# A change to a kernel

A Trainium2 kernel in Tile for eight cores. Each change is traced through the code before it is run; then its result is given, and at the end why.

## The inputs

From the reference program:

~~~python
D_MODEL = 1024
BATCH = 1
SEQ = 1024
DEPTH = 1
GRID_W = 64
CTX_LEN = 256
RET_HEADS = 8
RET_DK = 64
RET_DV = 64
RET_W = RET_HEADS * RET_DK
RET_VW = RET_HEADS * RET_DV
RET_CHUNK = 128
NA_HEADS = 8
NA_DH = 64
NA_W = NA_HEADS * NA_DH
NA_WIN_H = 8
NA_WIN_W = 16
D_FF = 4 * D_MODEL
ROPE_BASE = 10000.0
EPS = 1e-6
NEG_INF = -1e30
IN_COLS = 2 * RET_W + 2 * RET_VW + 3 * NA_W + 2 * D_MODEL
SPLIT_AT = (RET_W, 2 * RET_W, 2 * RET_W + RET_VW, 2 * RET_W + 2 * RET_VW,
            2 * RET_W + 2 * RET_VW + NA_W, 2 * RET_W + 2 * RET_VW + 2 * NA_W,
            2 * RET_W + 2 * RET_VW + 3 * NA_W)
kernel_name = 'hybrid_retention_natten_dit_block'
_drawn_inputs = setup_float32
def setup_float32(seed: int = 0) -> dict:
    key = jax.random.key(0)
    ks = jax.random.split(key, 18)
    def nrm(k, shape, s):
        return jax.random.normal(k, shape, jnp.float32) * s
    base_logit = jnp.asarray(np.log(2.0 ** (5 + np.arange(RET_HEADS)) - 1.0), jnp.float32)
    return {
        'x': nrm(ks[0], (BATCH, SEQ, D_MODEL), 1.0),
        'c': nrm(ks[1], (BATCH, D_MODEL), 1.0),
        'ctx': nrm(ks[2], (BATCH, CTX_LEN, D_MODEL), 1.0),
        'c_ctx': nrm(ks[3], (D_MODEL,), 1.0),
        'w_ada': nrm(ks[4], (DEPTH, D_MODEL, 6 * D_MODEL), 0.5 * D_MODEL ** -0.5),
        'b_ada': nrm(ks[5], (DEPTH, 6 * D_MODEL), 0.02),
        'norm_pre_mix': 1.0 + nrm(ks[6], (DEPTH, D_MODEL), 0.02),
        'norm_post_mix': 1.0 + nrm(ks[7], (DEPTH, D_MODEL), 0.02),
        'norm_pre_ffn': 1.0 + nrm(ks[8], (DEPTH, D_MODEL), 0.02),
        'norm_post_ffn': 1.0 + nrm(ks[9], (DEPTH, D_MODEL), 0.02),
        'w_in': nrm(ks[10], (DEPTH, D_MODEL, IN_COLS), D_MODEL ** -0.5),
        'ret_decay_logit': base_logit[None, None, :] + nrm(ks[11], (DEPTH, 2, RET_HEADS), 0.05),
        'w_ret_out': nrm(ks[12], (DEPTH, RET_VW, D_MODEL), RET_VW ** -0.5),
        'na_rpb': nrm(ks[13], (DEPTH, NA_HEADS, 2 * NA_WIN_H - 1, 2 * NA_WIN_W - 1), 0.02),
        'w_na_out': nrm(ks[14], (DEPTH, NA_W, D_MODEL), NA_W ** -0.5),
        'w_o': nrm(ks[15], (DEPTH, D_MODEL, D_MODEL), D_MODEL ** -0.5),
        'w_ff1': nrm(ks[16], (DEPTH, D_MODEL, D_FF), D_MODEL ** -0.5),
        'w_ff2': nrm(ks[17], (DEPTH, D_FF, D_MODEL), D_FF ** -0.5),
    }
def setup_float32(seed=0):
    import zlib
    import numpy as np
    out = dict(_drawn_inputs(seed))
    spreads = {}
    factors = {'norm_pre_mix': 4.958,
     'norm_post_mix': 22.74,
     'norm_pre_ffn': 30.889,
     'norm_post_ffn': 32.518,
     'na_rpb': 30.199}
    for name, (base, spread) in spreads.items():
        noise = np.random.default_rng([zlib.crc32(name.encode()), seed]).standard_normal(out[name].shape)
        drawn = base * np.exp(spread * noise) if base else spread * noise
        out[name] = __import__('jax').numpy.asarray(drawn.astype(out[name].dtype))
    for name, factor in factors.items():
        out[name] = (out[name] * factor).astype(out[name].dtype)
    return out
def setup_inputs():
    return {k: jnp.asarray(v).astype(jnp.bfloat16) for k, v in setup_float32(0).items()}
~~~

## The kernel

This version passes the check below. Parts that the changes do not touch are left out, as marked.

~~~python
import numpy as np
import ml_dtypes
import concourse.bass as bass
from concourse import mybir
from concourse.libnrt import PhysicalAddress, get_dma_mask_from_physical, logical_to_physical_core_id
BF = mybir.dt.bfloat16
F32 = mybir.dt.float32
ACTF = mybir.ActivationFunctionType
ALU = mybir.AluOpType
AX = mybir.AxisListType
GROUPS = [list(range(8))]
P = 128
BIG = 1e30
OFF = {
    "rbs": 51200,
    "ycat": 57856,
# ... lines 17 to 24 left out
    "wc": 31744,
    "w1_4": 32768,
    "wgf": 36864,
    "nbi": 40960,
    "w1_5": 40960,
    "nbe0": 42752,
    "nbe1": 44288,
    "nbe6": 45824,
    "nbe7": 47360,
# ... lines 34 to 42 stand in the diff
    "rt": 57856,
    "nb": 59904,
    "v1": 61952,
# ... lines 46 to 51 stand in the diff
    "x1": 67584,
    "kst": 67584,
    "x2": 69632,
    "tk": 16384,
    "x3": 71680,
    "x4": 73728,
    "w2_01": 73728,
    "qk": 74752,
    "x5": 75776,
    "kw": 77824,
    "x6": 77824,
    "qT": 79872,
    "x7": 79872,
    "qfb": 81920,
    "c0": 81920,
    "w2_02": 81920,
    "kT": 83968,
    "c1": 83968,
    "wada1": 86016,
    "gs": 86016,
    "wada2": 90112,
    "w2_03": 90112,
    "w2_10": 98304,
    "xT": 98304,
    "w2_11": 106496,
    "w2_12": 114688,
    "w7": 114688,
    "wg": 122880,
    "w2_13": 122880,
    "xcT": 126976,
# ... lines 82 to 102 left out
def _tables():
# ... lines 104 to 117 left out
    jr = np.stack([127 - idx, idx], 1).astype(np.float32)
    cr = np.stack([255 - idx, idx, 127 - idx, idx + 128], 1).astype(np.float32)
# ... lines 120 to 123 left out
    cm = np.where(ok, 0.0, BIG).astype(np.float32)
    cf = np.concatenate([A, B, E, jr, cr, cm], 1).astype(np.float32)
    return np.eye(P).astype(ml_dtypes.bfloat16), cb, cf, sel
def kernel(tc, ins, outs):
# ... lines 128 to 137 left out
    w_ada = ins["w_ada"][0].rearrange("(k p) f -> p k f", p=P)
    out = outs[0][0]
    pid = nc.sync.partition_id()
    sync_dep = mybir.DependencyInfo(mybir.DependencyClass.Sync, mybir.DependencyReason.DATA)
    def after(dma, inst):
        tc.add_manual_dep(dma.ins, inst.ins.name, sync_dep, reason="pace")
# ... lines 144 to 150 left out
    ):
        def T(name, shape, dt):
            return mp.tile(shape, dt, name=name, offset=OFF[name])
        def big():
            return pp.tile([P, 1024], F32, name="big", tag="big")
        def mm():
            return pp.tile([P, 512], F32, name="mm", tag="mm")
        def tp():
            return pp.tile([P, 8, P], BF, name="tp", tag="tp")
        def flat(ap):
            return ap.rearrange("p a b -> p (a b)")
        cb = p.tile([P, cb_np.shape[1]], BF, name="cb")
        cf = p.tile([P, cf_np.shape[1]], F32, name="cf")
        identt = p.tile([P, P], BF, name="ident")
        ident = identt[:]
        cosd = cb[:, 0:512].rearrange("p (t h) -> p t h", h=64)
        sind = cb[:, 512:1024].rearrange("p (t h) -> p t h", h=64)
        tA, tB, tE = cf[:, 0:128], cf[:, 128:256], cf[:, 256:384]
        jr, cr, cm = cf[:, 384:386], cf[:, 386:390], cf[:, 390:454]
        ag1 = p.tile([P, 8, 4], F32, name="ag1")
        m2 = p.tile([P, 8, 4], F32, name="m2")
        G = p.tile([P, 8, 256], BF, name="G")
        yT = p.tile([P, 8, P], BF, name="yT")
        cc_cm = tc.collective(replica_groups=GROUPS, shared_outs=[ag1[:], m2[:], G[:], yT[:]], sems=4)
        cc = cc_cm.__enter__()
        def send(i, dst, src, **kw):
            return cc.remote_dma_broadcast_einops(dst, src, remote_sem=cc.sems[i], **kw)
# ... lines 178 to 180 left out
        v1b = T("v1b", [24, P], BF)
        lg = p.tile([P, 2], BF, name="lg")
        rp = T("rp", [16, P], BF)
        ones = p.tile([P, P], BF, name="ones")
        nc.gpsimd.memset(ones[:], 1.0)
        nc.gpsimd.memset(rp[:], 0.0)
        neghalf = p.tile([P, 8], F32, name="neghalf")
        nc.gpsimd.memset(neghalf[:], -0.5)
        nc.sync.dma_start(out=v1[0:8, :], in_=ins["c"][0].rearrange("(k p) -> k p", p=P))
        nc.scalar.dma_start(out=identt[:], in_=id_d[:])
        nc.sync.dma_start(out=v1[8:16, :], in_=ins["c_ctx"].rearrange("(k p) -> k p", p=P))
        xt = []
        def loadx(i, eng=nc.sync):
            t = T(f"x{i}" if i < 8 else f"c{i - 8}", [P, 1024], BF)
            eng.dma_start(out=t[:], in_=x[i * P:(i + 1) * P, :] if i < 8 else ins["ctx"][0][(i - 8) * P:(i - 7) * P, :])
            xt.append(t)
        loadx(0, nc.scalar)
# ... lines 198 to 213 stand in the diff
        loadw(6, 3)
        def spin(n, w=512):
            d = big()
            for _ in range(n):
                nc.tensor.matmul(d[:, 0:w], lhsT=ones[:], rhs=ones[:].unsqueeze(1).to_broadcast([P, w // P, P]), start=True, stop=True)
        ssx = p.tile([P, 10], F32, name="ssx")
        rsx = p.tile([P, 10], F32, name="rsx")
        xT = T("xT", [P, 8, 1024], BF)
        xcT = T("xcT", [P, 8, 256], BF)
        def xprep(i):
            pt = tp()
            for b in range(8):
                nc.tensor.transpose(pt[:, b, :], xt[i][:, b * P:(b + 1) * P], ident)
            nc.vector.tensor_copy(xT[:, :, i * P:(i + 1) * P] if i < 8 else xcT[:, :, (i - 8) * P:(i - 7) * P], pt[:])
        def stats(i):
            sq = wk.tile([P, 1024], BF, name="sq", tag="sq")
            nc.scalar.activation(out=sq[:], in_=xt[i][:], func=ACTF.Square, scale=1.0 / 32, accum_out=ssx[:, i:i + 1])
            nc.gpsimd.tensor_scalar(out=rsx[:, i:i + 1], in0=ssx[:, i:i + 1], scalar1=1e-6, scalar2=None, op0=ALU.add)
            nc.gpsimd.tensor_tensor(out=rsx[:, i:i + 1], in0=rsx[:, i:i + 1], in1=neghalf[:, 0:1], op=ALU.pow)
        warm = p.tile([P, 1], F32, name="warm")
        nc.scalar.activation(out=warm[:], in_=ones[:, 0:1], func=ACTF.Tanh)
        spin(4)
        pv = tp()
        nc.tensor.transpose(pv[:, 0, 0:16], v1[:], ident[0:16, 0:16])
# ... lines 238 to 240 left out
        nc.scalar.activation(out=th[:], in_=vc[:, 0:16], func=ACTF.Tanh, scale=0.5)
        nc.vector.tensor_scalar(out=th[:], in0=th[:], scalar1=0.5, scalar2=0.5, op0=ALU.mult, op1=ALU.add)
        sil = p.tile([P, 16], F32, name="sil")
        nc.vector.tensor_tensor(out=sil[:], in0=th[:], in1=vc[:, 0:16], op=ALU.mult)
        sl = p.tile([P, 4, 8], BF, name="sl")
        silv = sil[:].rearrange("p (l k) -> p l k", l=2)
        nc.vector.tensor_copy(sl[:, 0:2, :], silv)
        nc.vector.tensor_tensor(out=sl[:, 2:4, :], in0=silv, in1=sl[:, 0:2, :], op=ALU.subtract)
        xprep(0)
        lf = p.tile([P, 2], F32, name="lf")
        ax = p.tile([P, 2], F32, name="ax")
        u = p.tile([P, 2], F32, name="u")
        nc.scalar.activation(out=ax[:], in_=lg[:], func=ACTF.Abs)
        nc.scalar.activation(out=u[:], in_=ax[:], func=ACTF.Exp, scale=-1.0)
        nc.vector.tensor_scalar(out=u[:], in0=u[:], scalar1=1.0, scalar2=None, op0=ALU.add)
        nc.scalar.activation(out=ax[:], in_=u[:], func=ACTF.Ln)
        nc.vector.tensor_scalar(out=lf[:], in0=lg[:], scalar1=0.0, scalar2=None, op0=ALU.min)
        nc.scalar.activation(out=warm[:], in_=ones[:, 0:1], func=ACTF.Tanh)
        pa = mm()
        for j in range(2):
            for k in range(8):
                nc.tensor.matmul(pa[:, 4 * j:4 * j + 4], lhsT=wada1[:, k, j * P:(j + 1) * P], rhs=sl[:, :, k], start=(k == 0), stop=(k == 7))
# ... lines 263 to 266 left out
        am_ = nc.vector.tensor_tensor(out=am[:], in0=pav[:, :, 0:2], in1=pav[:, :, 2:4], op=ALU.add)
        n_ = send(0, ag1[:], flat(am[:]), repeat="R p c -> S p R c")
        recv(0, n_, ag1[:])
        xprep(1)
        pv = tp()
        nc.tensor.transpose(pv[:, 0, 0:24], v1b[:], ident[0:24, 0:24])
        nc.vector.tensor_copy(vc[:, 16:40], pv[:, 0, 0:24])
        spin(2)
# ... lines 275 to 281 stand in the diff
        dmask = p.tile([P, P], BF, name="dmask")
        qdec = p.tile([P, P], BF, name="qdec")
        g128 = p.tile([P, 1], F32, name="g128")
        kd = p.tile([P, 6], F32, name="kd")
        kde = p.tile([P, 6], F32, name="kde")
        nc.vector.memset(ln8[:], float(-np.log(8.0)))
        nc.vector.tensor_tensor(out=lf[:], in0=lf[:], in1=ax[:], op=ALU.subtract)
        nc.vector.tensor_copy(lv[0:64, :], lf[0:64, 0:1])
        nc.vector.tensor_copy(lv[64:128, :], lf[64:128, 1:2])
        for i in range(4, 6):
            loadx(i)
        loadw(0, 4)
        loadw(1, 5)
        nc.sync.dma_start(out=cb[:], in_=cb_d[:])
        for i in range(6, 10):
            loadx(i)
        sel = T("D", [20, 10, P], BF)
# ... lines 299 to 317 stand in the diff
        w2 = {}
        pace = []
        def paced(dma):
            if len(pace) > 1:
                after(dma, pace[-2])
            pace.append(dma)
            return dma
# ... lines 325 to 327 left out
        def loadw2(n, q):
            w2[n, q] = T(f"w2_{n}{q}", [P, 8, 512], BF)
            return paced(nc.sync.dma_start(out=w2[n, q][:], in_=w2v[:, q * 8:q * 8 + 8, n * 512:(n + 1) * 512]))
        wm = T("wm", [P, 8, 1024], BF)
        paced(nc.sync.dma_start(out=wm[0:64], in_=ins["w_ret_out"][0].rearrange("(h p) f -> p h f", p=64)))
        paced(nc.sync.dma_start(out=wm[64:128], in_=ins["w_na_out"][0].rearrange("(h p) f -> p h f", p=64)))
        wo = T("wo", [P, 8, 1024], BF)
        wov = ins["w_o"][0].rearrange("(k p) f -> p k f", p=P)
        for i in range(2):
            paced(nc.sync.dma_start(out=wo[:, 4 * i:4 * i + 4, :], in_=wov[:, 4 * i:4 * i + 4, :]))
        xown = p.tile([P, 1024], BF, name="xown")
        nc.sync.dma_start(out=xown[:], in_=x[bass.ds(pid * P, P), :])
        for i in range(2):
            loadw1(i)
        tk = T("tk", [P, 8, 5, 64], BF)
        wf = T("wf", [P, 8, 7, 64], BF)
        wc = T("wc", [P, 8, 5, 64], BF)
        wgf = T("wgf", [P, 8, 256], BF)
        bb = p.tile([P, 320], BF, name="bb")
        def tokproj(t):
            ps = mm()
            for k in range(8):
                nc.tensor.matmul(ps[:, 0:320], lhsT=xT[:, k, t * P:(t + 1) * P], rhs=flat(wf[:, k, 2:7, :]), start=(k == 0), stop=(k == 7))
            nc.vector.scalar_tensor_tensor(out=flat(tk[:, t]), in0=ps[:, 0:320], scalar=rsx[:, t:t + 1], in1=bb[:], op0=ALU.mult, op1=ALU.add)
# ... lines 352 to 354 left out
        sg = p.tile([P, 8, 64], BF, name="sg")
        tg = wk.tile([P, 8, 64], BF, name="tg", tag="gp")
        qk = T("qk", [P, 8, 3, 64], BF)
        kw = T("kw", [P, 8, 2, 64], BF)
        def rope(hf):
            s = slice(hf * 4, hf * 4 + 4)
            sw = wk.tile([P, 4, 2, 64], BF, name="sw", tag="sw")
# ... lines 362 to 364 left out
            nc.vector.tensor_tensor(out=qk[:, s, 0:2], in0=tk[:, s, 0:4:3, :], in1=cosd[:, s].unsqueeze(2).to_broadcast([P, 4, 2, 64]), op=ALU.mult)
            nc.vector.tensor_tensor(out=qk[:, s, 0:2], in0=qk[:, s, 0:2], in1=sw[:], op=ALU.add)
            nc.scalar.copy(out=qk[:, s, 2], in_=qk[:, s, 1])
        def qkproj(n):
            w = 512 if n < 2 else 256
            ps = mm()
            for k in range(8):
                nc.tensor.matmul(ps[:, 0:w], lhsT=flat((wf if n < 2 else wc)[:, k, 0:2, :]),
                                 rhs=xT[:, k, n * 512:(n + 1) * 512] if n < 2 else xcT[:, k, :], start=(k == 0), stop=(k == 7))
            tt = wk.tile([P, 512], F32, name="tt", tag="sb")
            nc.vector.tensor_tensor(out=tt[:, 0:w], in0=ps[:, 0:w], in1=rbs[:, n * 512:n * 512 + w], op=ALU.mult)
            kd_ = kst[:, n * 512:(n + 1) * 512] if n < 2 else kcst[:]
            l = n // 2
            nc.scalar.activation(out=kd_[64:128], in_=tt[64:128, 0:w], func=ACTF.Identity, bias=bt[64:128, l:l + 1])
            if n < 2:
                s = slice(n * 512, (n + 1) * 512)
                nc.scalar.activation(out=qst[0:64, s], in_=tt[0:64, :], func=ACTF.Identity, scale=-0.125, bias=bq[:, 0:1])
                nc.gpsimd.tensor_copy(qst[64:128, s], qst[0:64, s])
            nc.vector.scalar_tensor_tensor(out=kd_[0:64], in0=tt[64:128, 0:w], scalar=bt[64:128, l:l + 1], in1=kd_[64:128], op0=ALU.add, op1=ALU.subtract)
# ... lines 384 to 386 left out
        def row_rstd():
            nc.vector.tensor_copy(rhl[:, 0, :], rsx[:])
            nc.vector.tensor_tensor(out=rhl[:, 1, :], in0=rsx[:], in1=rhl[:, 0, :], op=ALU.subtract)
            prs = tp()
            nc.tensor.transpose(prs[0:20, 0, :], flat(rhl[:]), ident)
            nc.vector.tensor_copy(rsT[:], prs[0:20, 0, :])
        def row_bcast():
            rb = [big(), big()]
            for t in range(10):
                nc.tensor.matmul(rb[t // 8][:, t % 8 * P:(t % 8 + 1) * P], lhsT=sel[:, t, :], rhs=rsT[:], start=True, stop=True)
            nc.scalar.copy(out=rbs[:, 0:1024], in_=rb[0][:])
            nc.scalar.copy(out=rbs[:, 1024:1280], in_=rb[1][:, 0:256])
        m1 = p.tile([P, 2, 16], F32, name="m1")
        amul = p.tile([P, 2, 8], F32, name="amul")
        shb = p.tile([P, 2, 8], BF, name="shb")
        nc.vector.tensor_tensor(out=m1[:].rearrange("p l g -> p g l"), in0=ag1[:].rearrange("p r (j l) -> p (r j) l", l=2),
# ... lines 403 to 442 stand in the diff
        bt = p.tile([P, 2], F32, name="bt")
        nc.vector.tensor_copy(bt[:], pbt[:, 0:2])
# ... lines 445 to 518 stand in the diff
            k0 = P * (0 if t < 2 else (4 if t >= 6 else t - 2))
            nl = 512 if edge else 640
            w = nl + 256
            q_ = qst[:, t * P:(t + 1) * P]
            S = big()
            nc.tensor.matmul(S[:, 0:512], lhsT=q_, rhs=kst[:, k0:k0 + 512], start=True, stop=True)
            if not edge:
                nc.tensor.matmul(S[:, 512:640], lhsT=q_, rhs=kst[:, k0 + 512:k0 + 640], start=True, stop=True)
            nc.tensor.matmul(S[:, nl:w], lhsT=q_, rhs=kcst[:], start=True, stop=True)
            sb = wk.tile([P, 896], F32, name="sb", tag="sb")
            mn = wk.tile([P, 1], F32, name="mn", tag="mn", bufs=4)
            nc.vector.tensor_tensor_reduce(out=sb[:, 0:w], in0=S[:, 0:w], in1=flat(nbias[t][:])[:, 0:w],
                                           scale=1.0, scalar=3e38, op0=ALU.add, op1=ALU.min, accum_out=mn[:])
            pr = wk.tile([P, 896], BF, name="pr", tag="pr")
            sm = wk.tile([P, 1], F32, name="sm", tag="sm", bufs=4)
            nc.scalar.activation(out=pr[:, 0:w], in_=sb[:, 0:w], func=ACTF.Exp, scale=-1.0, bias=mn[:, 0:1], accum_out=sm[:])
            nap[t] = (pr, sm, w // P, k0 // P)
        def na_transpose(t):
            pr, sm, nblk, base = nap[t]
            pt = tp()
            for j in range(nblk):
                nc.tensor.transpose(pt[:, j, :], pr[:, j * P:(j + 1) * P], ident)
            prT = wk.tile([P, 7, P], BF, name="prT", tag="prT")
            if t % 2 == 0:
# ... lines 543 to 558 stand in the diff
        GT = [p.tile([P, 1024], BF, name=f"gt{j}") for j in range(2)]
        dg = []
        def second_modulation():
            nc.vector.scalar_tensor_tensor(out=amul2[:], in0=m2f[:, 16:24], scalar=1.0, in1=gv[:, 8:16], op0=ALU.add, op1=ALU.mult)
            nc.vector.tensor_tensor(out=gg[:, 0, :], in0=m2f[:, 0:8], in1=gv[:, 0:8], op=ALU.mult)
            nc.vector.tensor_tensor(out=gg[:, 1, :], in0=m2f[:, 24:32], in1=gv[:, 16:24], op=ALU.mult)
# ... lines 565 to 656 stand in the diff
        nc.scalar.activation(out=sq[:], in_=xown[:], func=ACTF.Square, scale=1.0 / 32, accum_out=ssxo[:])
        nc.vector.tensor_scalar(out=ssxo[:], in0=ssxo[:], scalar1=1e-6, scalar2=None, op0=ALU.add)
# ... lines 659 to 666 stand in the diff
        cc_cm.__exit__(None, None, None)
        after(loadw1(2), y_)
        for i in range(3, 8):
            loadw1(i)
        for n, q in ((0, 0), (0, 1), (0, 2), (0, 3), (1, 0), (1, 1)):
            loadw2(n, q)
        gate_rows(0)
        gate_rows(1)
        Gf = flat(G[:])
        mt = wk.tile([P, 1024], BF, name="mt", tag="sq")
        mT = wk.tile([P, 8, P], BF, name="mT", tag="sq")
        yps = [mm(), mm()]
        def merge(q):
            s = slice(q * 256, (q + 1) * 256)
            pR = tp2()
            pN2 = tp2()
            for h in range(8):
                nc.tensor.matmul(pR[:, 0:256], lhsT=yT[0:64, h, :], rhs=wm[0:64, h, s], start=(h == 0), stop=(h == 7))
                nc.tensor.matmul(pN2[:, 0:256], lhsT=yT[64:128, h, :], rhs=wm[64:128, h, s], start=(h == 0), stop=(h == 7))
            ma = wk.tile([P, 256], BF, name="ma", tag="pr")
            nc.vector.scalar_tensor_tensor(out=ma[:], in0=Gf[:, s], scalar=1.0, in1=pR[:, 0:256], op0=ALU.add, op1=ALU.mult)
            mb = wk.tile([P, 256], BF, name="mb", tag="prT")
            nc.vector.scalar_tensor_tensor(out=mb[:], in0=Gf[:, 1024 + q * 256:1024 + (q + 1) * 256], scalar=1.0, in1=pN2[:, 0:256], op0=ALU.add, op1=ALU.mult)
            nc.vector.tensor_tensor(out=mt[:, s], in0=ma[:], in1=mb[:], op=ALU.add)
        def merge_t(q):
            pt = tp()
            for b in range(2):
                nc.tensor.transpose(pt[:, b, :], mt[:, (q * 2 + b) * P:(q * 2 + b + 1) * P], ident)
            nc.scalar.mul(mT[:, q * 2:q * 2 + 2, :], pt[:, 0:2, :], 0.5)
        def merge_o(q, ns=(0, 1)):
            for k in range(2 * q, 2 * q + 2):
                for n in ns:
                    s = slice(n * 512, (n + 1) * 512)
# ... lines 700 to 764 left out
        for q in range(8):
            ps = mm()
# ... lines 767 to 792 left out
        with tc.collective(replica_groups=GROUPS, shared_outs=[every[:]], sems=2) as cc:
# ... lines 794 to 796 left out
            for arm in tc.SwitchCoreId([mybir.EngineType.Pool], n=128):
                rank = arm.logical % 8
                base = arm.logical - rank
                home = logical_to_physical_core_id(base, arm.node_id_4)
                if rank:
                    to = PhysicalAddress.from_phys(home)
                    for n in range(2):
                        cc.remote_dma(every[:, n, rank - 1], fin[:, n], remote_sem=cc.sems[n], pid=to.pnc, routing_id=to.rid,
# ... lines 805 to 812 left out
~~~

## The check

Each version is built for the chip and then run in the instruction-level simulator with its race detector on. The run must end, and the outputs must be finite and agree with the reference within bounds. A version can fail by a data race, a semaphore race, a deadlock, NaN or inf, wrong values, a read of memory that it has not written, or a refusal by the build. The simulator fills memory that was never written with NaN and refuses most reads of bytes that still belong to an earlier tile. Tile gives a tile its slot at its first write; tiles of one tag take their slots in the order in which the code first writes them, while other ready work may be reordered; a deadlock over slots is found when the kernel is built.

## Change 1, to the kernel above

~~~diff
--- before.py
+++ after.py
@@ -34,9 +34,7 @@
     "At": 49152,
     "w1_6": 49152,
     "osq": 51200,
-    "qq": 51200,
     "on": 53248,
-    "R": 54272,
     "Rb": 56320,
     "ckw": 57344,
     "w1_7": 57344,
@@ -46,6 +44,10 @@
     "v2": 62208,
     "rp": 62464,
     "v1b": 62720,
+    "gtab": 62976,
+    "ysb": 74752,
+    "msk": 121856,
+    "dgi": 69632,
     "x0": 65536,
     "w2_00": 65536,
     "qst": 65536,
@@ -198,16 +200,16 @@
         loadx(1, nc.scalar)
         wada1 = T("wada1", [P, 8, 256], BF)
         nc.sync.dma_start(out=wada1[:], in_=w_ada[:, :, bass.ds(pid * 256, 256)])
-        nc.scalar.dma_start(out=lg[:], in_=ins["ret_decay_logit"].rearrange("a b c -> a (b c)").partition_broadcast(P).rearrange("p a b -> p (a b)"))
-        nc.scalar.dma_start(out=v1b[0:8, :], in_=ins["norm_pre_mix"][0].rearrange("(k p) -> k p", p=P))
-        nc.scalar.dma_start(out=v1b[8:24, :], in_=ins["b_ada"][0][0:2048].rearrange("(k p) -> k p", p=P))
-        nc.scalar.dma_start(out=rp[1:16, 48:79], in_=ins["na_rpb"][0, 0])
+        nc.sync.dma_start(out=lg[:], in_=ins["ret_decay_logit"].rearrange("a b c -> a (b c)").partition_broadcast(P).rearrange("p a b -> p (a b)"))
+        nc.sync.dma_start(out=v1b[0:8, :], in_=ins["norm_pre_mix"][0].rearrange("(k p) -> k p", p=P))
+        nc.sync.dma_start(out=v1b[8:24, :], in_=ins["b_ada"][0][0:2048].rearrange("(k p) -> k p", p=P))
         w7 = T("w7", [P, 8, 7, 64], BF)
         def loadw(slot, s):
             return nc.sync.dma_start(out=w7[:, :, slot, :], in_=w_in4[:, :, s, bass.ds(pid * 64, 64)])
         for i in range(2, 4):
             loadx(i)
         loadw(2, 1)
+        nc.sync.dma_start(out=rp[1:16, 48:79], in_=ins["na_rpb"][0, 0])
         loadw(3, 2)
         loadw(4, 6)
         loadw(5, 0)
@@ -275,7 +277,7 @@
         xprep(2)
         spin(2)
         xprep(3)
-        spin(8)
+        spin(3)
         lv = p.tile([P, 1], F32, name="lv")
         ln8 = p.tile([P, 1], F32, name="ln8")
         tmp = p.tile([P, P], F32, name="mtmp")
@@ -299,19 +301,19 @@
         nc.sync.dma_start(out=flat(sel[:]), in_=sel_d[:])
         nc.sync.dma_start(out=cf[:], in_=cf_d[:])
         nc.sync.dma_start(out=pad_d[:], in_=rp[:].unsqueeze(1).to_broadcast([16, 64, P]))
+        rt = T("rt", [P, 15, 64], BF)
         wg = T("wg", [P, 8, 256], BF)
         nc.sync.dma_start(out=wg[:], in_=w_in[:, :, bass.ds(pid * 256 + 3584, 256)])
         v2 = T("v2", [28, P], BF)
         nc.sync.dma_start(out=v2[24:28, :], in_=ins["b_ada"][0][bass.ds(pid * 512 + 2048, 512)].rearrange("(k p) -> k p", p=P))
         for j, nm in enumerate(("norm_post_mix", "norm_pre_ffn", "norm_post_ffn")):
             nc.sync.dma_start(out=v2[8 * j:8 * j + 8, :], in_=ins[nm][0].rearrange("(k p) -> k p", p=P))
-        wada2 = T("wada2", [P, 8, 512], BF)
-        nc.sync.dma_start(out=wada2[:], in_=w_ada[:, :, bass.ds(pid * 512 + 2048, 512)])
-        rt = T("rt", [P, 15, 64], BF)
         pda = pad_d[:]
         for rr in range(2):
             src = bass.AP(pda.tensor, pda.offset + (1 - rr) * 8192 + 63, [[127, 64], [8192, 15], [1, 64]])
             nc.sync.dma_start(out=rt[rr * 64:(rr + 1) * 64, :, :], in_=src)
+        wada2 = T("wada2", [P, 8, 512], BF)
+        nc.sync.dma_start(out=wada2[:], in_=w_ada[:, :, bass.ds(pid * 512 + 2048, 512)])
         w1v = ins["w_ff1"][0].rearrange("(k p) f -> p k f", p=P)
         w2v = ins["w_ff2"][0].rearrange("(k p) f -> p k f", p=P)
         w1 = {}
@@ -403,40 +405,67 @@
                                 in1=vc[:, 24:40].unsqueeze(2).to_broadcast([P, 16, 2]), op=ALU.add)
         nc.vector.scalar_tensor_tensor(out=amul[:], in0=m1[:, :, 8:16], scalar=1.0, in1=vc[:, 16:24].unsqueeze(1).to_broadcast([P, 2, 8]), op0=ALU.add, op1=ALU.mult)
         nc.vector.tensor_copy(shb[:], m1[:, :, 0:8])
+        msk = T("msk", [P, 512], BF)
+        nc.gpsimd.memset(msk[:], 1.0)
+        nc.gpsimd.memset(msk[:].rearrange("p (e s) -> p e s", s=8)[:, :, 0], 0.0)
         for k in range(8):
             nc.vector.tensor_scalar(out=wf[:, k, 2:7, :], in0=w7[:, k, 2:7, :], scalar1=amul[:, 0, k:k + 1], scalar2=None, op0=ALU.mult)
-        pb = mm()
+        def bias_row(w, l, n):
+            ps = mm()
+            for k in range(8):
+                nc.tensor.matmul(ps[:, 0:n], lhsT=shb[:, l, k:k + 1].to_broadcast([P, P]), rhs=w(k), start=(k == 0), stop=(k == 7))
+            return ps
+        pb = bias_row(lambda k: flat(w7[:, k, 2:7, :]), 0, 320)
+        for i in range(3):
+            stats(i)
+        nc.scalar.copy(out=bb[:], in_=pb[:, 0:320])
+        for i in range(3, 10):
+            stats(i)
         for k in range(8):
-            nc.tensor.matmul(pb[:, 0:320], lhsT=shb[:, 0, k:k + 1].to_broadcast([P, P]), rhs=flat(w7[:, k, 2:7, :]), start=(k == 0), stop=(k == 7))
-        stats(0)
-        stats(1)
-        nc.scalar.copy(out=bb[:], in_=pb[:, 0:320])
-        for i in range(2, 10):
-            stats(i)
+            nc.scalar.mul(wc[:, k], w7[:, k, 0:5, :], amul[:, 1, k:k + 1])
+        nb = T("nb", [P, 15, 64], BF)
+        nbias = {}
+        def edge_table(t, e0):
+            te = T(f"nbe{t}", [P, 12, 64], BF)
+            nc.gpsimd.tensor_copy(te[:, 0:8, :], nb[:, e0:e0 + 8, :])
+            nc.gpsimd.memset(te[:, 8:12, :], 0.0)
+            nbias[t] = te
+        ti = T("nbi", [P, 14, 64], BF)
+        for t in (2, 3, 4, 5):
+            nbias[t] = ti
+        gtab = T("gtab", [P, 512], F32)
+        def decays():
+            nc.vector.tensor_tensor(out=kd[:, 0:2], in0=jr, in1=lf[:], op=ALU.mult)
+            nc.vector.tensor_tensor(out=kd[:, 2:6].rearrange("p (a b) -> p a b", b=2), in0=cr.rearrange("p (a b) -> p a b", b=2),
+                                    in1=lf[:].unsqueeze(1).to_broadcast([P, 2, 2]), op=ALU.mult)
+            nc.scalar.activation(out=kde[:], in_=kd[:], func=ACTF.Exp, bias=ln8[:, 0:1])
+            nc.vector.tensor_scalar(out=tmp[:], in0=tA, scalar1=lf[:, 0:1], scalar2=None, op0=ALU.mult)
+            nc.vector.scalar_tensor_tensor(out=tmp[:], in0=tB, scalar=lf[:, 1:2], in1=tmp[:], op0=ALU.mult, op1=ALU.add)
+            nc.scalar.activation(out=dmask[:], in_=tmp[:], func=ACTF.Exp, bias=ln8[:, 0:1])
+            nc.scalar.activation(out=qdec[:], in_=tE, func=ACTF.Exp, scale=lv[:, 0:1])
+            nc.scalar.activation(out=g128[:], in_=lv[:], func=ACTF.Exp, scale=128.0)
+            nc.scalar.mul(gtab[:], msk[:], g128[:, 0:1])
         tokproj(0)
         tokproj(1)
         for t in range(4, 10):
             xprep(t)
-            tokproj(t - 2)
+            if t < 9:
+                tokproj(t - 2)
             if 4 <= t < 8:
                 for k in range(2 * t - 8, 2 * t - 6):
                     nc.vector.tensor_scalar(out=wf[:, k, 0:2, :], in0=w7[:, k, 0:2, :], scalar1=amul[:, 0, k:k + 1], scalar2=None, op0=ALU.mult)
-                    nc.vector.tensor_scalar(out=wc[:, k], in0=w7[:, k, 0:5, :], scalar1=amul[:, 1, k:k + 1], scalar2=None, op0=ALU.mult)
             if t == 6:
                 rope(0)
             if t == 8:
                 row_rstd()
-            if t == 9:
-                row_bcast()
-        nc.vector.tensor_tensor(out=kd[:, 0:2], in0=jr, in1=lf[:], op=ALU.mult)
-        nc.vector.tensor_tensor(out=kd[:, 2:6].rearrange("p (a b) -> p a b", b=2), in0=cr.rearrange("p (a b) -> p a b", b=2),
-                                in1=lf[:].unsqueeze(1).to_broadcast([P, 2, 2]), op=ALU.mult)
-        nc.scalar.activation(out=kde[:], in_=kd[:], func=ACTF.Exp, bias=ln8[:, 0:1])
-        nc.vector.tensor_scalar(out=tmp[:], in0=tA, scalar1=lf[:, 0:1], scalar2=None, op0=ALU.mult)
-        nc.vector.scalar_tensor_tensor(out=tmp[:], in0=tB, scalar=lf[:, 1:2], in1=tmp[:], op0=ALU.mult, op1=ALU.add)
-        nc.scalar.activation(out=dmask[:], in_=tmp[:], func=ACTF.Exp, bias=ln8[:, 0:1])
-        nc.scalar.activation(out=qdec[:], in_=tE, func=ACTF.Exp, scale=lv[:, 0:1])
-        nc.scalar.activation(out=g128[:], in_=lv[:], func=ACTF.Exp, scale=128.0)
+                nc.vector.scalar_tensor_tensor(out=nb[:], in0=rt[:], scalar=-1.0, in1=cm.unsqueeze(1).to_broadcast([P, 15, 64]), op0=ALU.mult, op1=ALU.add)
+        edge_table(0, 7)
+        edge_table(1, 5)
+        row_bcast()
+        tokproj(7)
+        decays()
+        for k in range(8):
+            nc.scalar.mul(wgf[:, k, :], wg[:, k, :], amul[:, 0, k:k + 1])
         pbt = mm()
         for k in range(8):
             nc.tensor.matmul(pbt[:, 0:2], lhsT=flat(w7[:, k, 0:2, :]), rhs=shb[:, :, k], start=(k == 0), stop=(k == 7))
@@ -445,74 +474,35 @@
         bq = p.tile([64, 1], F32, name="bq")
         nc.vector.tensor_scalar(out=bq[:], in0=bt[0:64, 0:1], scalar1=-0.125, scalar2=None, op0=ALU.mult)
         rope(1)
+        qkproj(2)
         qkproj(0)
-        qkproj(1)
         for j in range(2):
             nc.vector.tensor_scalar(out=kw[:, :, j, :], in0=qk[:, :, 0, :], scalar1=kde[:, j:j + 1], scalar2=None, op0=ALU.mult)
-        pbc = mm()
-        for k in range(8):
-            nc.tensor.matmul(pbc[:, 0:192], lhsT=shb[:, 1, k:k + 1].to_broadcast([P, P]), rhs=flat(w7[:, k, 2:5, :]), start=(k == 0), stop=(k == 7))
+        pbc = bias_row(lambda k: flat(w7[:, k, 2:5, :]), 1, 192)
         bbc = p.tile([P, 192], BF, name="bbc")
         nc.scalar.copy(out=bbc[:], in_=pbc[:, 0:192])
-        qkproj(2)
-        for k in range(8):
-            nc.vector.tensor_scalar(out=wgf[:, k, :], in0=wg[:, k, :], scalar1=amul[:, 0, k:k + 1], scalar2=None, op0=ALU.mult)
-        nc.scalar.activation(out=tg[:], in_=tk[:, :, 4, :], func=ACTF.Tanh, scale=0.5)
-        nc.gpsimd.tensor_scalar(out=tg[:], in0=tg[:], scalar1=1.0, scalar2=None, op0=ALU.add)
-        nb = T("nb", [P, 15, 64], BF)
-        nc.vector.scalar_tensor_tensor(out=nb[:], in0=rt[:], scalar=-1.0, in1=cm.unsqueeze(1).to_broadcast([P, 15, 64]), op0=ALU.mult, op1=ALU.add)
-        nbias = {}
-        def edge_table(t, e0):
-            te = T(f"nbe{t}", [P, 12, 64], BF)
-            nc.gpsimd.tensor_copy(te[:, 0:8, :], nb[:, e0:e0 + 8, :])
-            nc.gpsimd.memset(te[:, 8:12, :], 0.0)
-            nbias[t] = te
-        edge_table(0, 7)
-        edge_table(1, 5)
-        ti = T("nbi", [P, 14, 64], BF)
+        rsxh = p.tile([P, 8], F32, name="rsxh")
+        rinv = p.tile([P, 8], F32, name="rinv")
+        dgi = T("dgi", [P, 8, P], BF)
+        nc.vector.tensor_scalar(out=rsxh[:], in0=rsx[:, 0:8], scalar1=0.5, scalar2=None, op0=ALU.mult)
+        nc.vector.scalar_tensor_tensor(out=rinv[:], in0=ssx[:, 0:8], scalar=1e-6, in1=rsx[:, 0:8], op0=ALU.add, op1=ALU.mult)
+        qkproj(1)
         nc.gpsimd.tensor_copy(ti[:, 0:10, :], nb[:, 3:13, :])
         nc.gpsimd.memset(ti[:, 10:14, :], 0.0)
         nc.gpsimd.memset(ti[0:64, 8:10, :], BIG)
         nc.gpsimd.memset(ti[64:128, 0, :], BIG)
         nc.gpsimd.memset(ti[64:128, 9, :], BIG)
-        for t in (2, 3, 4, 5):
-            nbias[t] = ti
-        ck = p.tile([P, 2, 3, 64], BF, name="ck")
-        for t in range(2):
-            ps = mm()
-            for k in range(8):
-                nc.tensor.matmul(ps[:, 0:192], lhsT=xcT[:, k, t * P:(t + 1) * P], rhs=flat(wc[:, k, 2:5, :]), start=(k == 0), stop=(k == 7))
-            nc.vector.scalar_tensor_tensor(out=flat(ck[:, t]), in0=ps[:, 0:192], scalar=rsx[:, 8 + t:9 + t], in1=bbc[:], op0=ALU.mult, op1=ALU.add)
-        pbg = mm()
-        for k in range(8):
-            nc.tensor.matmul(pbg[:, 0:256], lhsT=shb[:, 0, k:k + 1].to_broadcast([P, P]), rhs=wg[:, k, :], start=(k == 0), stop=(k == 7))
-        bbg = p.tile([P, 256], BF, name="bbg")
-        nc.scalar.copy(out=bbg[:], in_=pbg[:, 0:256])
-        nc.gpsimd.tensor_tensor(out=sg[:], in0=tg[:], in1=tk[:, :, 4, :], op=ALU.mult)
-        pv2 = tp()
-        nc.tensor.transpose(pv2[:, 0, 0:28], v2[:], ident[0:28, 0:28])
-        gv = p.tile([P, 28], F32, name="gv")
-        nc.vector.tensor_copy(gv[:], pv2[:, 0, 0:28])
-        pa2 = mm()
-        for j in range(4):
-            for k in range(8):
-                nc.tensor.matmul(pa2[:, 2 * j:2 * j + 2], lhsT=wada2[:, k, j * P:(j + 1) * P], rhs=sl[:, 0:4:2, k], start=(k == 0), stop=(k == 7))
-        am2 = p.tile([P, 4], F32, name="am2")
-        pa2v = pa2[:, 0:8].rearrange("p (j l) -> p j l", l=2)
-        nc.vector.tensor_tensor(out=am2[:], in0=pa2v[:, :, 0], in1=gv[:, 24:28], op=ALU.add)
-        nc.vector.tensor_tensor(out=am2[:], in0=am2[:], in1=pa2v[:, :, 1], op=ALU.add)
-        nM = send(1, m2[:], am2[:], repeat="R p c -> S p R c")
-        loadw2(1, 2)
-        loadw2(1, 3)
+        for t in range(8):
+            nc.gpsimd.tensor_scalar(out=dgi[:, t, :], in0=ident, scalar1=rinv[:, t:t + 1], scalar2=None, op0=ALU.mult)
         ycat = T("ycat", [P, 8, P], BF)
         gs = T("gs", [P, 8, 256], BF)
+        bbg = p.tile([P, 256], BF, name="bbg")
         def gates(t):
             ps = mm()
+            nc.tensor.matmul(ps[:, 0:256], lhsT=dgi[:, t, :], rhs=bbg[:], start=True, stop=False)
             for k in range(8):
-                nc.tensor.matmul(ps[:, 0:256], lhsT=xT[:, k, t * P:(t + 1) * P], rhs=wgf[:, k, :], start=(k == 0), stop=(k == 7))
-            gp = wk.tile([P, 256], BF, name="gp", tag="sw")
-            nc.vector.scalar_tensor_tensor(out=gp[:], in0=ps[:, 0:256], scalar=rsx[:, t:t + 1], in1=bbg[:], op0=ALU.mult, op1=ALU.add)
-            nc.scalar.activation(out=gs[:, t, :], in_=gp[:], func=ACTF.Tanh, scale=0.5)
+                nc.tensor.matmul(ps[:, 0:256], lhsT=xT[:, k, t * P:(t + 1) * P], rhs=wgf[:, k, :], start=False, stop=(k == 7))
+            return nc.scalar.activation(out=gs[:, t, :], in_=ps[:, 0:256], func=ACTF.Tanh, scale=rsxh[:, t:t + 1])
         nap = {}
         def na_scores(t):
             edge = t in (0, 1, 6, 7)
@@ -543,16 +533,71 @@
                 nc.vector.tensor_copy(prT[:, 0:nblk, :], pt[:, 0:nblk, :])
             else:
                 nc.scalar.copy(out=prT[:, 0:nblk, :], in_=pt[:, 0:nblk, :])
-            nap[t] += (prT,)
-        def na_values(t):
-            pr, sm, nblk, base, prT = nap[t]
             rc = wk.tile([P, 1], F32, name="rc", tag="rc", bufs=4)
             nc.vector.reciprocal(out=rc[:], in_=sm[:])
+            nap[t] += (prT, rc)
+        def na_values(t):
+            pr, sm, nblk, base, prT, rc = nap[t]
             on_ = mm()
             for j in range(nblk):
                 vv = tk[:, base + j, 2, :] if j < nblk - 2 else ck[:, j - nblk + 2, 2, :]
                 nc.tensor.matmul(on_[:, 0:64], lhsT=prT[:, j, :], rhs=vv, start=(j == 0), stop=(j == nblk - 1))
             nc.vector.tensor_scalar(out=ycat[:, t, 64:128], in0=on_[:, 0:64], scalar1=rc[:, 0:1], scalar2=None, op0=ALU.mult)
+        na_scores(0)
+        na_scores(1)
+        ck = p.tile([P, 2, 3, 64], BF, name="ck")
+        for t in range(2):
+            ps = mm()
+            for k in range(8):
+                nc.tensor.matmul(ps[:, 0:192], lhsT=xcT[:, k, t * P:(t + 1) * P], rhs=flat(wc[:, k, 2:5, :]), start=(k == 0), stop=(k == 7))
+            nc.vector.scalar_tensor_tensor(out=flat(ck[:, t]), in0=ps[:, 0:192], scalar=rsx[:, 8 + t:9 + t], in1=bbc[:], op0=ALU.mult, op1=ALU.add)
+        ckw = T("ckw", [P, 2, 2, 64], BF)
+        nc.vector.tensor_tensor(out=ckw[:], in0=ck[:, :, 0, :].unsqueeze(2).to_broadcast([P, 2, 2, 64]),
+                                in1=kde[:, 2:6].rearrange("p (t j) -> p t j", j=2).unsqueeze(3).to_broadcast([P, 2, 2, 64]), op=ALU.mult)
+        qT = T("qT", [64, 8, P], BF)
+        qfb = T("qfb", [P, 8, P], BF)
+        kT = T("kT", [64, 8, P], BF)
+        pk = tp()
+        for c in range(8):
+            nc.tensor.transpose(pk[0:64, c, :], qk[:, c, 0, :], ident)
+        nc.scalar.copy(out=kT[:], in_=pk[0:64])
+        pq = tp()
+        for c in range(8):
+            nc.tensor.transpose(pq[:, c, :], flat(qk[:, c, 1:3, :]), ident)
+        nc.scalar.copy(out=qT[:], in_=pq[0:64])
+        nc.vector.tensor_tensor(out=qfb[:], in0=pq[:], in1=qdec[:].unsqueeze(1).to_broadcast([P, 8, P]), op=ALU.mult)
+        pbg = bias_row(lambda k: wg[:, k, :], 0, 256)
+        nc.scalar.copy(out=bbg[:], in_=pbg[:, 0:256])
+        pss = mm()
+        pse = pss[:].rearrange("p (e s) -> p s e", s=8)
+        for t in range(2):
+            nc.tensor.matmul(pse[:, 0, :], lhsT=flat(ckw[:, t]), rhs=ck[:, t, 1, :], start=(t == 0), stop=(t == 1))
+        for c in range(7):
+            nc.tensor.matmul(pse[0:64, c + 1, :], lhsT=kw[:, c, 0, :], rhs=tk[:, c, 1, :], start=True, stop=True)
+            nc.tensor.matmul(pse[64:128, c + 1, :], lhsT=kw[:, 7 - c, 1, :], rhs=tk[:, 7 - c, 1, :], start=True, stop=True)
+        Rb = T("Rb", [P, 512], BF)
+        nc.vector.tensor_tensor_scan(out=Rb[:], data0=gtab[:], data1=pss[:], initial=0.0, op0=ALU.mult, op1=ALU.add)
+        Rs = Rb[:].rearrange("p (e s) -> p s e", s=8)
+        pv2 = tp()
+        nc.tensor.transpose(pv2[:, 0, 0:28], v2[:], ident[0:28, 0:28])
+        gv = p.tile([P, 28], F32, name="gv")
+        nc.vector.tensor_copy(gv[:], pv2[:, 0, 0:28])
+        pa2 = mm()
+        for j in range(4):
+            for k in range(8):
+                nc.tensor.matmul(pa2[:, 2 * j:2 * j + 2], lhsT=wada2[:, k, j * P:(j + 1) * P], rhs=sl[:, 0:4:2, k], start=(k == 0), stop=(k == 7))
+        am2 = p.tile([P, 4], F32, name="am2")
+        pa2v = pa2[:, 0:8].rearrange("p (j l) -> p j l", l=2)
+        nc.vector.tensor_tensor(out=am2[:], in0=pa2v[:, :, 0], in1=gv[:, 24:28], op=ALU.add)
+        nc.vector.tensor_tensor(out=am2[:], in0=am2[:], in1=pa2v[:, :, 1], op=ALU.add)
+        nM = send(1, m2[:], am2[:], repeat="R p c -> S p R c")
+        loadw2(1, 2)
+        loadw2(1, 3)
+        edge_table(6, 3)
+        edge_table(7, 1)
+        nc.scalar.activation(out=tg[:], in_=tk[:, :, 4, :], func=ACTF.Tanh, scale=0.5)
+        nc.gpsimd.tensor_scalar(out=tg[:], in0=tg[:], scalar1=1.0, scalar2=None, op0=ALU.add)
+        nc.gpsimd.tensor_tensor(out=sg[:], in0=tg[:], in1=tk[:, :, 4, :], op=ALU.mult)
         m2f = m2[:].rearrange("p r j -> p (r j)")
         amul2 = p.tile([P, 8], F32, name="amul2")
         gg = p.tile([P, 2, 8], F32, name="gg")
@@ -565,92 +610,58 @@
         def gate_diag(j):
             dg.append(wk.tile([P, 8, P], BF, name="dg", tag="sq"))
             for b in range(8):
-                nc.vector.tensor_scalar(out=dg[j][:, b, :], in0=ident, scalar1=gg[:, j, b:b + 1], scalar2=None, op0=ALU.mult)
+                nc.gpsimd.tensor_scalar(out=dg[j][:, b, :], in0=ident, scalar1=gg[:, j, b:b + 1], scalar2=None, op0=ALU.mult)
         def gate_rows(j):
             for n in range(2):
                 ps = mm()
                 nc.tensor.matmul(ps[:], lhsT=ones[:], rhs=flat(dg[j][:, 4 * n:4 * n + 4, :]), start=True, stop=True)
                 nc.scalar.copy(out=GT[j][:, n * 512:(n + 1) * 512], in_=ps[:])
-        qT = T("qT", [64, 8, P], BF)
-        qfb = T("qfb", [P, 8, P], BF)
-        kT = T("kT", [64, 8, P], BF)
-        ckw = T("ckw", [P, 2, 2, 64], BF)
-        for t in range(2):
-            for j in range(2):
-                nc.vector.tensor_scalar(out=ckw[:, t, j, :], in0=ck[:, t, 0, :], scalar1=kde[:, 2 + 2 * t + j:3 + 2 * t + j], scalar2=None, op0=ALU.mult)
-        pk = tp()
-        for c in range(8):
-            nc.tensor.transpose(pk[0:64, c, :], qk[:, c, 0, :], ident)
-        nc.scalar.copy(out=kT[:], in_=pk[0:64])
-        pq = tp()
-        for c in range(8):
-            nc.tensor.transpose(pq[:, c, :], flat(qk[:, c, 1:3, :]), ident)
-        nc.scalar.copy(out=qT[:], in_=pq[0:64])
-        na_scores(0)
-        pst = mm()
-        for t in range(2):
-            nc.tensor.matmul(pst[:, 0:64], lhsT=flat(ckw[:, t]), rhs=ck[:, t, 1, :], start=(t == 0), stop=(t == 1))
-        R = T("R", [P, 8, 64], F32)
-        nc.vector.tensor_copy(R[:, 0, :], pst[:, 0:64])
-        pss = mm()
-        for c in range(8):
-            nc.tensor.matmul(pss[0:64, c * 64:(c + 1) * 64], lhsT=kw[:, c, 0, :], rhs=tk[:, c, 1, :], start=True, stop=True)
-            nc.tensor.matmul(pss[64:128, c * 64:(c + 1) * 64], lhsT=kw[:, 7 - c, 1, :], rhs=tk[:, 7 - c, 1, :], start=True, stop=True)
-        na_scores(1)
-        nc.vector.tensor_tensor(out=qfb[:], in0=pq[:], in1=qdec[:].unsqueeze(1).to_broadcast([P, 8, P]), op=ALU.mult)
-        for c in range(1, 8):
-            nc.vector.scalar_tensor_tensor(out=R[:, c, :], in0=R[:, c - 1, :], scalar=g128[:, 0:1], in1=pss[:, (c - 1) * 64:c * 64], op0=ALU.mult, op1=ALU.add)
-        Rb = T("Rb", [P, 8, 64], BF)
-        nc.scalar.copy(out=Rb[0:64], in_=R[0:64])
-        nc.scalar.copy(out=Rb[64:128], in_=R[64:128, ::-1, :])
         At = T("At", [P, 8, P], BF)
-        for h in range(2):
+        osq = T("osq", [P, 8, 64], F32)
+        on = T("on", [P, 8, 64], BF)
+        ors = p.tile([P, 8], F32, name="ors")
+        oss = p.tile([P, 8], F32, name="oss")
+        def ret_scores(h):
             pA = mm()
             for c in range(4):
                 nc.tensor.matmul(pA[:, c * P:(c + 1) * P], lhsT=kT[:, 4 * h + c, :], rhs=qT[:, 4 * h + c, :], start=True, stop=True)
             nc.vector.tensor_tensor(out=At[:, 4 * h:4 * h + 4], in0=pA[:].rearrange("p (c i) -> p c i", i=P), in1=dmask[:].unsqueeze(1).to_broadcast([P, 4, P]), op=ALU.mult)
-        na_transpose(0)
-        gates(0)
-        na_scores(2)
-        na_values(0)
-        po = mm()
-        for c in range(8):
-            nc.tensor.matmul(po[:, c * 64:(c + 1) * 64], lhsT=At[:, c, :], rhs=tk[:, c, 1, :], start=True, stop=False)
-            nc.tensor.matmul(po[:, c * 64:(c + 1) * 64], lhsT=qfb[:, c, :], rhs=Rb[:, c, :], start=False, stop=True)
-        osq = T("osq", [P, 8, 64], F32)
-        nc.scalar.activation(out=osq[:], in_=po[:].rearrange("p (c e) -> p c e", e=64), func=ACTF.Square, scale=0.25)
-        on = T("on", [P, 8, 64], BF)
-        ors = p.tile([P, 8], F32, name="ors")
-        oss = p.tile([P, 8], F32, name="oss")
-        nc.vector.tensor_copy(on[:], po[:].rearrange("p (c e) -> p c e", e=64))
-        nc.gpsimd.tensor_tensor(out=sg[:], in0=sg[:], in1=on[:], op=ALU.mult)
-        for t in range(1, 8):
+        def ret_values():
+            po = mm()
+            for c in range(8):
+                o = po[:, c * 64:(c + 1) * 64]
+                nc.tensor.matmul(o, lhsT=At[:, c, :], rhs=tk[:, c, 1, :], start=True, stop=False)
+                nc.tensor.matmul(o, lhsT=qfb[0:64, c, :], rhs=Rs[0:64, c, :], start=False, stop=False)
+                nc.tensor.matmul(o, lhsT=qfb[64:128, c, :], rhs=Rs[64:128, 7 - c, :], start=False, stop=True)
+            pov = po[:].rearrange("p (c e) -> p c e", e=64)
+            nc.scalar.activation(out=osq[:], in_=pov, func=ACTF.Square, scale=0.25)
+            nc.vector.tensor_tensor(out=on[:], in0=pov, in1=sg[:], op=ALU.mult)
+        ysb = T("ysb", [P, 8, P], BF)
+        for t in range(8):
             na_transpose(t)
             if t < 6:
                 na_scores(t + 2)
-            if t == 1:
+            if t < 2:
+                ret_scores(t)
+            if t == 2:
+                ret_values()
+            if t == 3:
                 nc.vector.tensor_reduce(out=oss[:], in_=osq[:], axis=AX.X, op=ALU.add)
                 nc.gpsimd.tensor_scalar(out=ors[:], in0=oss[:], scalar1=4e-6, scalar2=None, op0=ALU.add)
                 nc.gpsimd.tensor_tensor(out=ors[:], in0=ors[:], in1=neghalf[:], op=ALU.pow)
-                edge_table(6, 3)
-                edge_table(7, 1)
+                nc.gpsimd.tensor_tensor(out=ycat[:, :, 0:64], in0=on[:], in1=ors[:].unsqueeze(2).to_broadcast([P, 8, 64]), op=ALU.mult)
                 recv(1, nM, m2[:])
-            if t == 3:
-                nc.vector.tensor_tensor(out=ycat[:, :, 0:64], in0=sg[:], in1=ors[:].unsqueeze(2).to_broadcast([P, 8, 64]), op=ALU.mult)
-            if t < 7:
-                gates(t)
-            else:
+            if t == 4:
+                second_modulation()
+                gate_diag(0)
+                gate_diag(1)
+            if t >= 1:
+                gates(t - 1)
+            if t == 7:
                 py = tp()
                 for c in range(6):
                     nc.tensor.transpose(py[:, c, :], ycat[:, c, :], ident)
                 nc.vector.tensor_copy(ysb[:, 0:6], py[:, 0:6])
-                gates(7)
-            if t == 4:
-                second_modulation()
-            if t in (5, 6):
-                gate_diag(t - 5)
-            if t == 6:
-                ysb = wk.tile([P, 8, P], BF, name="ysb", tag="sb")
             na_values(t)
         ssxo = p.tile([P, 1], F32, name="ssxo")
         sq = wk.tile([P, 1024], BF, name="sq", tag="sq")
@@ -659,8 +670,9 @@
         py2 = tp()
         for t in range(6, 8):
             nc.tensor.transpose(py2[:, t, :], ycat[:, t, :], ident)
-        y_ = nc.vector.tensor_copy(ysb[:, 6:8], py2[:, 6:8])
+        nc.vector.tensor_copy(ysb[:, 6:8], py2[:, 6:8])
         nY = send(3, yT[:], ysb[:], rearrange="R p S c -> S p R c")
+        y_ = gates(7)
         nG = send(2, G[:], gs[:], rearrange="R p S c -> S p R c")
         recv(3, nY, yT[:])
         recv(2, nG, G[:])
~~~

### Trace

1. Hunks in order.
 - Offsets: drops `qq`, `R`; adds `gtab` 62976, `ysb` 74752, `msk` 121856, `dgi` 69632.
 - Loads: `lg`, `v1b`, `rp` move to the sync queue; `rt` is loaded before `wada2`; `spin(8)` becomes `spin(3)`.
 - Projection: `msk`, `bias_row` (tag `mm`), `gtab`, `decays`; `wc` and `wgf` are scaled on ScalarE; `nb` and two edge tables move ahead of `row_bcast`.
 - Gates: the bias enters through `dgi` and `bbg` in PSUM; tag `sw` is no longer used by gates.
 - Retention state: strided `pse` in one `mm` bank, one scan into `Rb`; `R` and `pst` go.
 - Output: `ret_scores`, `ret_values` with three matmuls per chunk into one `mm` bank; `gate_diag` on GpSimd; `gates(7)` comes after the `yT` send.

2. Do the new offsets collide? `w7` is 8·7·64·2 = 7168 bytes from 114688, ending at 121856. `msk` takes 1024 bytes to 122880, where `wg` starts. `gtab` takes 2048 bytes, 62976 to 65024; `v1b` ends at 62976 and `x0` starts at 65536. `dgi` takes 2048 bytes at 69632 to 71680, exactly `x2`, whose readers `xprep(2)` and `stats(2)` come earlier. `kst` ends at 69632. `ysb`, 74752 to 76800, covers part of `qk`, whose last readers, the `kw` products and the transposes, come before the loop. `w2_12` and `w2_13` are loaded after the reads of `msk`, `w7` and `wg`. These closures hold for printed names; the offset of `sel` is in left-out lines.

3. Is `rt` ready early? `pad_d` is written by the DMA from `rp`, then `rt` reads `pad_d`, in that code order. `rp` is memset and then loaded before it. `nb` (59904 to 61824) is computed at `t == 8` from `rt` and `cm`, both loaded above. `ycat` covers `rt` but is first written later. `edge_table(0, 7)` reads `nb` rows 7 to 14, within 15.

4. Does the scan give the old recurrence? Old: slot 0 is the context state, and slot c is `g128` times slot c-1 plus `pss` c-1. New: column e·8+s, where `msk` is 0 at s = 0, so the state restarts with `pss` there. At s = 1 it is `g128`·state plus the chunk 0 product, and at s = 7 chunk 6. The loop `range(7)` writes s = 1..7 and the two `ckw` matmuls s = 0, so all 512 columns are written. `start=True` clears bits, not data, and the context group ends before the others open. The scan reads one tensor from PSUM and one from SBUF, which VectorE allows. Whether a bf16 scan output trips a builder check, the Trainium skill does not say.

5. Is the backward half indexed properly? The old copy placed `R[64:128, ::-1]`, so chunk c used state 7-c. The new line reads `Rs[64:128, 7 - c, :]`; for c = 0 that is 7, for c = 3 it is 4, for c = 7 it is 0. The algebra is equal, now as two contractions of 64 rows.

6. What do those two contractions do on the array? The lines are `matmul(o, lhsT=qfb[0:64, c, :], ...)` followed directly by `matmul(o, lhsT=qfb[64:128, c, :], ...)`. The first starts at partition 0 with K = 64, and the second at partition 64 with K = 64. The Trainium skill's TensorE page takes the row position from the operands' start partition, so these are two row tiles of the same tiling mode, and such tiles run concurrently. Both write `o = po[:, c * 64:(c + 1) * 64]`. `po` is 512 fp32, one 2 KiB bank; `o` is 64 columns on all 128 partitions. For c = 0 both hit columns 0:64, for c = 3 columns 192:256, for c = 7 columns 448:512, always the same bank and all four quadrants.

7. Does something order the pair? Both are TensorE instructions on one tile, so only queue order holds them. The skill's PSUM page states that different row tiles may not access one bank at the same time and that software must synchronize; two TensorE writes from different row tiles of one tiling mode into one bank and quadrant raise the collision, at 4 or more fp32 columns. Here there are 64. In-order completion of matmuls does not remove overlap in the bank. No instruction of another engine sits between the two, so no semaphore wait separates them. The K = 128 matmul before them shares rows with each but does not separate the pair.

8. Is this pattern present elsewhere? `merge` also uses rows 0:64 and 64:128, but writes `pR` and `pN2`, two PSUM tiles. The `pse` pairs contract all 128 rows and differ in output partitions, 0:64 against 64:128, so they are column tiles in different quadrants. `ret_scores` uses rows 0:64 alone. The removed form contracted `qfb[:, c, :]` over 128 rows in one matmul. Hence the split in `ret_values` is the only same-bank row-tile pair in the printed lines.

9. Gates: `rinv` = (`ssx`+1e-6)·`rsx` = 1/`rsx`, so the diagonal matmul adds `bbg`/`rsx`. The activation scale 0.5·`rsx` then restores half of the old argument. `bbg` is copied before `gates(0)` in iteration 1, and `dgi` is filled earlier. The scale is a per-partition operand and the input is PSUM, both legal on ScalarE.

10. Slots: could `sq` after the loop lock with `dg`? Both `dg` tiles may hold tag `sq` until `gate_rows`, while `gates(7)` is a ScalarE instruction coded after `sq`. An unslotted `sq` lets the ready `gates(7)` activation go first, so no cycle is forced; the pool depth itself is left out. `rc`, made in `na_transpose`, has 4 slots and is read in the same iteration. `py` reads chunks 0 to 5, written by iteration 6.

11. `y_` is now the `gates(7)` activation, and `after(loadw1(2), y_)` takes an instruction as before. The `ysb` send reads columns written by both copies.

12. Weighing: the layout, the scan algebra and the gate bias close. The one fault is `ret_values`, where two row tiles write the same `po` bank back to back for every c, on every schedule that keeps them adjacent. The arithmetic would be right, so a value error is not expected to be the first report. The forecast is a PSUM bank conflict between two unordered TensorE writes, with some doubt over whether the detector treats row tiles as concurrent.

Verdict before the run: it fails with a data race (chance of passing: 24 in 100).

### Result

The version deadlocked.

~~~text
concourse.bass_interp.DeadlockException: Deadlock detected!
Tile sq_1232 (needed by I-1233, InstActivation from kernel.py::668) is waiting for a slot of tag 'sq' (without tag= or offset=, a tile's tag is its name) of pool 'work' (bufs=2); all of that tag's slots are held by dg_1084, dg_1093.
Tile mm_1281 (needed by I-1282, InstMatmult from kernel.py::617) is waiting for a slot of tag 'mm' (without tag= or offset=, a tile's tag is its name) of pool 'psum' (bufs=2); all of that tag's slots are held by mm_1240, mm_1278.
If the tiles on a line above must be live at the same time, raise bufs= for their tag or give some of them another tag.
Core 0, ins I-1234, InstTensorScalarPtr from kernel.py::669 deadlocked waiting for instruction I-1233, InstActivation from kernel.py::668 to complete in instruction I-1234
Core 0, ins I-1238, InstTensorCopy from kernel.py::673 deadlocked waiting for instruction I-1234, InstTensorScalarPtr from kernel.py::669 to start in instruction I-1238
Core 0, ins I-1239, InstRemoteDMABroadcastHostgenTriggerAnt from kernel.py::179 deadlocked waiting for instruction I-1238, InstTensorCopy from kernel.py::673 to complete in instruction I-1239
Core 0, ins I-1250, InstActivation from kernel.py::505 deadlocked waiting for instruction I-1233, InstActivation from kernel.py::668 to start in instruction I-1250
Core 0, ins I-1251, InstRemoteDMABroadcastHostgenTriggerAnt from kernel.py::179 deadlocked waiting for instruction I-1250, InstActivation from kernel.py::505 to complete in instruction I-1251
Core 0, ins I-1251, InstRemoteDMABroadcastHostgenTriggerAnt from kernel.py::179 deadlocked waiting for instruction I-1239, InstRemoteDMABroadcastHostgenTriggerAnt from kernel.py::179 to start in instruction I-1251
Core 0, ins I-1252, InstRemoteWaitInc from kernel.py::181 deadlocked waiting for instruction I-1239, InstRemoteDMABroadcastHostgenTriggerAnt from kernel.py::179 to complete in instruction I-1252
[cut]
~~~

## Trying a fix

The first line says that `sq_1232`, needed by I-1233, the own-row Square, finds both `sq` slots held by `dg_1084` and `dg_1093`. Only the `gate_rows` matmuls release these. The second says that the `gate_rows` matmul I-1282 lacks an `mm` slot: `mm_1278` is an earlier `gate_rows` tile, and `mm_1240` is the tile of `gates(7)`. Its reader I-1250 stands behind I-1233 on ScalarE, which closes the cycle. Step 10 assumed that I-1250 would pass I-1233. Moving `gates(7)` after the Square set this off; before, both `mm` slots could serve `gate_rows(0)`. The message is cut. The Square needs a slot that does not depend on `gate_rows`. Tag `sb` has one, as `ysb` left it: its slots hold 3584 bytes and `sq` needs 2048. This keeps `gates(7)` behind the `yT` send.

~~~diff
--- before.py
+++ after.py
@@ -665,5 +665,5 @@
             na_values(t)
         ssxo = p.tile([P, 1], F32, name="ssxo")
-        sq = wk.tile([P, 1024], BF, name="sq", tag="sq")
+        sq = wk.tile([P, 1024], BF, name="sq", tag="sb")
         nc.scalar.activation(out=sq[:], in_=xown[:], func=ACTF.Square, scale=1.0 / 32, accum_out=ssxo[:])
         nc.vector.tensor_scalar(out=ssxo[:], in0=ssxo[:], scalar1=1e-6, scalar2=None, op0=ALU.add)
~~~

The last two `sb` tiles are freed by the Exp activations of `na_scores(6)` and `na_scores(7)`, coded earlier, so the Square can start, `gates(7)` frees its `mm` slot and `gate_rows` runs. No space is added, and `mt` and `mT` then follow the two `dg` tiles. The deadlock may have hidden the row-tile pair in `ret_values`, which the detector might report; left-out users of `sb` are a smaller risk. A pass is more likely than not. Chance of passing: 76 in 100.

The patched version failed with a data race.

~~~text
concourse.bass_interp.WorkerRaceCondition: Worker process crashed during simulation: 1 (exit code 1), 2 (exit code 1), 3 (exit code 1), 4 (exit code 1), 5 (exit code 1), 6 (exit code 1), 7 (exit code 1), 8 (exit code 1)
Worker 1 raised bass_rust.PsumBankConflict: PSUM bank conflict (core 0): PE WRITE(mm_966) and the earlier PE WRITE(mm_966) both use PSUM bank 6, partitions 0-31, and nothing orders them: the earlier instruction is PE instruction #768 and engine PE is only synchronized with PE instructions through #744. PSUM collision: two Tensor Engine matmuls from different row tiles (stationary operands at SBUF partitions 0 and 64, tiling mode 64x128) write the same PSUM bank quadrant (partitions 0-127 and 0-127) without ordering. The PE array runs different row tiles of one tiling mode concurrently; on trn2 [cut]
[cut]
~~~

### A second try, on top of the first

The deadlock is gone; the first cause held, and a fault it hid now shows. The message, cut at the end, names two PE writes of `mm_966` in PSUM bank 6, from row tiles at SBUF partitions 0 and 64, mode 64x128. It reports PE instruction #768 as the earlier write and synchronization only through #744. Of the printed lines, only `ret_values` fits: `qfb[0:64]` and `qfb[64:128]` both write `o` in `po`, as steps 6 and 7 found. The K=64 matmuls are the change's. A repair must contract all 128 rows at once, with the backward states reversed beforehand. Two ScalarE copies do this into `R`, bf16 over `gtab`, dead after the scan; the scan stays. A second PSUM output would need a sum before the Square. `merge` uses two tiles, and `pse` contracts full rows.

~~~diff
--- before.py
+++ after.py
@@ -46,4 +46,5 @@
     "v1b": 62720,
     "gtab": 62976,
+    "R": 62976,
     "ysb": 74752,
     "msk": 121856,
@@ -579,4 +580,7 @@
         nc.vector.tensor_tensor_scan(out=Rb[:], data0=gtab[:], data1=pss[:], initial=0.0, op0=ALU.mult, op1=ALU.add)
         Rs = Rb[:].rearrange("p (e s) -> p s e", s=8)
+        R = T("R", [P, 8, 64], BF)
+        nc.scalar.copy(out=R[0:64], in_=Rs[0:64])
+        nc.scalar.copy(out=R[64:128], in_=Rs[64:128, ::-1, :])
         pv2 = tp()
         nc.tensor.transpose(pv2[:, 0, 0:28], v2[:], ident[0:28, 0:28])
@@ -632,6 +636,5 @@
                 o = po[:, c * 64:(c + 1) * 64]
                 nc.tensor.matmul(o, lhsT=At[:, c, :], rhs=tk[:, c, 1, :], start=True, stop=False)
-                nc.tensor.matmul(o, lhsT=qfb[0:64, c, :], rhs=Rs[0:64, c, :], start=False, stop=False)
-                nc.tensor.matmul(o, lhsT=qfb[64:128, c, :], rhs=Rs[64:128, 7 - c, :], start=False, stop=True)
+                nc.tensor.matmul(o, lhsT=qfb[:, c, :], rhs=R[:, c, :], start=False, stop=True)
             pov = po[:].rearrange("p (c e) -> p c e", e=64)
             nc.scalar.activation(out=osq[:], in_=pov, func=ACTF.Square, scale=0.25)
~~~

Both matmuls of a chunk now contract 128 rows, so `po` sees no differing row tiles. Chunk c meets forward slot c and backward slot 7 - c, as before. `R` takes 1024 of the 2048 bytes of `gtab`, is written after the scan has read them, and is read before `w1_7` lands there. The reversed slice of a rearranged view is a small build risk; an untested race or value fault later in the run is the larger one. Chance of passing: 84 in 100.

The patched version passed the check.

The run confirms the full-row contraction and the reversed slice into `R`; the patched version was not run on a chip. It cures both faults. It gives up the direct read of `Rs`: two ScalarE copies now stand between scan and matmuls. The second try's "must contract all 128 rows at once" is too strong: separate PSUM tiles, as in `merge`, would also keep the banks apart. The first try ran the slot change alone; the full-row matmul and its two copies were run only together, on top of it.

## Why change 1 failed

Slots: this kernel stands inside `tc.manual_schedule()`, where instructions of one engine keep the order in which the kernel wrote them, so a reader that would drain an `mm` slot cannot pass an activation that waits for `sq`. The first message shows this for the Square and the `gates(7)` activation: I-1250 waits for I-1233 to start. In the passing kernel `gates(7)` stood before the Square, so both `mm` tiles of `gate_rows(0)` could be placed and one `sq` slot came free.

Row tiles: by the same page, TensorE writes from different row tiles of one tiling mode into one bank and quadrant collide, and software has to keep them apart. Measured on trn2, 4 or more fp32 columns per matmul raise the error, and 1 or 2 give wrong sums without one, so a narrower output is not safe either. Queue order does not. The passing kernel was protected because each matmul into `po` contracted all 128 rows.

On a chip. The build stops while the instructions are being ordered, so no program exists and nothing reaches a chip.

The trace in hindsight. Step 10 met the place of the deadlock and closed it wrongly: "An unslotted `sq` lets the ready `gates(7)` activation go first, so no cycle is forced". The message shows that activation waiting for the Square to start. The step also never followed `mm`: the printed order Square, `y_ = gates(7)`, `gate_rows(0)` fills both `mm` slots with tiles whose readers stand behind the Square. `yps = [mm(), mm()]` and the two live `dg` tiles show that a depth of two was plausible for both tags.

Step 11 checked only that `y_` is an instruction, not what its new place holds.

Steps 6 and 7 hold: once the ring was gone, the second run reported exactly their row tiles, so the detector does treat them as concurrent, which step 12 doubted. Step 12 was wrong to call the pair "the one fault". Its forecast of a data race missed the first result, because the deadlock came before it, but it named the second.

To carry over. When a change moves an instruction that drains a PSUM tile behind one on the same engine that waits for a pool slot, follow what must run to free that slot, and count the slots of every tag that this work needs. One fault found does not end the search, since another may stop the build before it.
